# A change to a kernel

A Trainium2 kernel in Tile. Each change is traced through the code before it is run; then its result is given, and at the end why.

## The inputs

From the reference program:

~~~python
D_MODEL = 1024
BATCH = 1
SEQ = 512
DEPTH = 2
GRID_W = 64
CTX_LEN = 256
D_FF = 2816
GLA_HEADS = 4
GLA_DK = 64
GLA_DV = 128
GLA_QK = GLA_HEADS * GLA_DK
GLA_V = GLA_HEADS * GLA_DV
GLA_RANK = 16
GLA_TAU = 16.0
GLA_CHUNK = 64
MLA_HEADS = 4
MLA_D_NOPE = 128
MLA_D_ROPE = 64
MLA_D_V = 128
MLA_D_CQ = 384
MLA_D_CKV = 128
MLA_SCALE = (MLA_D_NOPE + MLA_D_ROPE) ** -0.5
NA_HEADS = 16
NA_HEAD_DIM = 64
NA_KH = 8
NA_KW = 16
ROPE_BASE = 10000.0
Q_BLOCK = 128
EPS = 1e-6
N_EVEN = (DEPTH + 1) // 2
N_ODD = DEPTH // 2
ALPHA = (2 * DEPTH) ** 0.25
BETA = (8 * DEPTH) ** -0.25
EVEN_SIZES = (GLA_QK, GLA_QK, GLA_V, GLA_V, GLA_RANK, GLA_RANK, MLA_D_CQ, MLA_D_CKV, MLA_D_ROPE)
EVEN_OUT_IN = GLA_V + MLA_HEADS * MLA_D_V
NA_WIDTH = NA_HEADS * NA_HEAD_DIM
kernel_name = 'hybrid_gla_mla_natten_macaron_deepnorm'
_drawn_inputs = setup_inputs
def setup_inputs(seed: int = 0) -> dict:
    key = jax.random.key(seed)
    it = iter(list(jax.random.split(key, 32)))
    nrm = lambda shape, scale: jax.random.normal(next(it), shape, jnp.float32) * scale
    D = D_MODEL
    gate_base = jnp.tile(jnp.concatenate([jnp.zeros((2 * D,), jnp.float32), jnp.ones((D,), jnp.float32)]), 3)
    return {
        'x': nrm((BATCH, SEQ, D), 1.0),
        'c': nrm((BATCH, D), 1.0),
        'ctx': nrm((BATCH, CTX_LEN, D), 1.0),
        'c_ctx': nrm((D,), 1.0),
        'ada_w': nrm((DEPTH, D, 9 * D), 0.5 * D ** -0.5),
        'ada_b': gate_base + nrm((DEPTH, 9 * D), 0.02),
        'ffn1_w_in': nrm((DEPTH, D, 2 * D_FF), D ** -0.5),
        'ffn1_w_out': nrm((DEPTH, D_FF, D), BETA * D_FF ** -0.5),
        'ffn2_w_in': nrm((DEPTH, D, 2 * D_FF), D ** -0.5),
        'ffn2_w_out': nrm((DEPTH, D_FF, D), BETA * D_FF ** -0.5),
        'even_w_in': nrm((N_EVEN, D, sum(EVEN_SIZES)), D ** -0.5),
        'gla_wg2_f': nrm((N_EVEN, GLA_RANK, GLA_QK), GLA_RANK ** -0.5),
        'gla_bg_f': nrm((N_EVEN, GLA_QK), 0.5),
        'gla_wg2_b': nrm((N_EVEN, GLA_RANK, GLA_QK), GLA_RANK ** -0.5),
        'gla_bg_b': nrm((N_EVEN, GLA_QK), 0.5),
        'gla_norm_g': 1.0 + nrm((N_EVEN, GLA_DV), 0.02),
        'mla_q_norm_g': 1.0 + nrm((N_EVEN, MLA_D_CQ), 0.02),
        'mla_kv_norm_g': 1.0 + nrm((N_EVEN, MLA_D_CKV), 0.02),
        'mla_w_uq': nrm((N_EVEN, MLA_D_CQ, MLA_HEADS * (MLA_D_NOPE + MLA_D_ROPE)), MLA_D_CQ ** -0.5),
        'mla_w_ukv': nrm((N_EVEN, MLA_D_CKV, MLA_HEADS * (MLA_D_NOPE + MLA_D_V)), MLA_D_CKV ** -0.5),
        'even_w_out': nrm((N_EVEN, EVEN_OUT_IN, D), BETA * EVEN_OUT_IN ** -0.5),
        'na_w_in': nrm((N_ODD, D, 3 * NA_WIDTH), D ** -0.5),
        'na_rpb': nrm((N_ODD, NA_HEADS, 2 * NA_KH - 1, 2 * NA_KW - 1), 0.5),
        'na_w_out': nrm((N_ODD, NA_WIDTH, D), BETA * NA_WIDTH ** -0.5),
    }
def setup_inputs(seed=0):
    import zlib
    import numpy as np
    out = dict(_drawn_inputs(seed))
    spreads = {}
    factors = {'gla_wg2_f': 2.762,
     'gla_wg2_b': 2.682,
     'gla_norm_g': 8.0,
     'mla_q_norm_g': 8.0,
     'mla_kv_norm_g': 8.0,
     'na_rpb': 4.718}
    for name, (base, spread) in spreads.items():
        noise = np.random.default_rng([zlib.crc32(name.encode()), seed]).standard_normal(out[name].shape)
        drawn = base * np.exp(spread * noise) if base else spread * noise
        out[name] = __import__('jax').numpy.asarray(drawn.astype(out[name].dtype))
    for name, factor in factors.items():
        out[name] = (out[name] * factor).astype(out[name].dtype)
    return out
~~~

## The kernel

This version passes the check below. Parts that the changes do not touch are left out, as marked.

~~~python
from contextlib import ExitStack
import numpy as np
import concourse.bass as bass
import concourse.tile as tile
from concourse import mybir
from concourse.masks import make_identity
F32 = mybir.dt.float32
F32R = mybir.dt.float32r
BF16 = mybir.dt.bfloat16
U8 = mybir.dt.uint8
AF = mybir.ActivationFunctionType
ALU = mybir.AluOpType
AX = mybir.AxisListType
D = 1024
S = 512
CTX = 256
GRID_W = 64
ROWS = S // GRID_W
DFF = 2816
NF = DFF // 128
KT = D // 128
ALPHA = 4 ** 0.25
EPS = 1e-6
TAU = 16.0
LEVELS = (64, 32, 16, 8, 4, 2, 1)
LAT = (0, 1, 2, 3)
CTXT = (4, 5)
ALLT = (4, 5, 0, 1, 2, 3)
NEG = -1e30
class Net:
    def __init__(self, tc, a, es):
        self.tc, self.nc, self.a = tc, tc.nc, a
        nc = self.nc
        pool = lambda n, bufs=1, space=None: es.enter_context(
            tc.tile_pool(name=n, bufs=bufs, space=space) if space is not None else tc.tile_pool(name=n, bufs=bufs))
        self.const = pool("const")
        self.small = pool("small", 4)
        self.wp = pool("wp", 3)
        self.xp = pool("xp", 1)
        self.ps = pool("ps", 1, bass.MemoryType.PSUM)
        self.dram = pool("dram", 1, bass.MemoryType.DRAM)
        self.n, self.eo = 0, False
        self.rawpool = (self.wp, "raw", 3)
        c = self.const
        self.ident = c.tile([128, 128], F32, name="ident")
        make_identity(nc, self.ident)
        self.neghalf = c.tile([128, 8], F32, name="neghalf")
        nc.vector.memset(self.neghalf, -0.5)
        self.modt = [c.tile([128, 2, 72], F32, name=f"mod{l}") for l in range(2)]
        self.mod = [[t[:, w] for w in range(2)] for t in self.modt]
        crow = [self.T(self.wp, "raw", 3, [128, 1024])[:1] for w in range(2)]
        for w in range(2):
            nc.scalar.dma_start(crow[w], a["cvec"][w:w + 1])
        self.silT = c.tile([128, 8, 2], F32, name="silT")
        nc.scalar.dma_start(self.silT, a["cvecT"].rearrange("p (k w) -> p k w", w=2))
        self.x = {}
        for i in ALLT:
            src = a["x"][i * 128:(i + 1) * 128] if i < 4 else a["ctx"][(i - 4) * 128:(i - 3) * 128]
            self.x[i] = self.X(name="x")
            nc.gpsimd.dma_start(self.x[i], src)
        self.adab = c.tile([128, 144], F32, name="adab")
        nc.scalar.dma_start(self.adab, a["ada_b"])
        scales = self.adab.rearrange("p (l g c k) -> p (l g) c k", l=2, g=3, c=3)[:, :, 1]
        nc.gpsimd.tensor_scalar(scales, scales, 1.0, 0.0, op0=ALU.add, op1=ALU.add)
        self.sil = c.tile([128, 2, 1024], F32, name="sil")
        ones = self.t2(name="ones")[:1, :128]
        nc.vector.memset(ones, 1.0)
        nc.scalar.activation(self.silT, self.silT, AF.Silu)
        for w in range(2):
            nc.scalar.activation(crow[w], crow[w], AF.Silu)
            for half in range(2):
                ps = self.OQ()
                lo = half * 512
                nc.tensor.matmul(ps, lhsT=ones, rhs=crow[w][:, lo:lo + 512], start=True, stop=True)
                nc.any.tensor_copy(self.sil[:, w, lo:lo + 512], ps)
        self.xd = self.dram.tile([6, 128, 1024], F32, name="xd")
    def loadconst(self):
        nc, a, c = self.nc, self.a, self.const
        ld = lambda n, shape, dt=F32: (lambda t: (nc.scalar.dma_start(t, a[n]), t)[1])(c.tile(shape, dt, name=n))
        self.tri = ld("tri", [128, 256])
        self.swp = ld("swp", [128, 384])
        self.wg = ld("wg", [33, 512])
        self.gn = ld("gn", [128, 128])
        self.qkg = ld("qkg", [128, 4])
        self.mask = c.tile([128, 7, 128], U8, name="mask")
        nc.gpsimd.tensor_copy(self.mask, self.raw(a["mask"], 896)[:, :896].rearrange("p (l t) -> p l t", l=7))
    def nm(self, s):
        self.n += 1
        return f"{s}_{self.n}"
    def T(self, pool, tag, bufs, shape, dt=F32, name=None):
        return pool.tile(list(shape), dt, tag=tag, bufs=bufs, name=self.nm(name or tag))
    def X(self, shape=(128, 1024), dt=F32, name="x"):
        return self.T(self.xp, "X", 6, shape, dt, name)
    def XA(self, shape=(128, 2, 512), dt=F32R, name="xa"):
        return self.T(self.xp, "XA", 8, shape, dt, name)
    def XB(self, shape=(128, 2, 256), dt=F32R, name="xb"):
        return self.T(self.xp, "XB", 8, shape, dt, name)
    def t2(self, shape=(128, 512), dt=F32, name="t2"):
        return self.T(self.xp, "t2", 2, shape, dt, name)
    def MM(self):
        return self.T(self.ps, "mm", 2, [128, 1024])
    def OP(self):
        return self.T(self.ps, "op", 2, [128, 512])
    def OQ(self):
        return self.T(self.ps, "oq", 2, [128, 512])
    def EO(self):
        self.eo = not self.eo
        return self.OP() if self.eo else self.OQ()
    def sm(self, w, name="s"):
        return self.small.tile([128, w], F32, tag=f"{name}{w}", name=self.nm(name))
    def raw(self, src, cols=1024):
        pool, tag, bufs = self.rawpool
        t = self.T(pool, tag, bufs, [128, 1024])
        self.nc.sync.dma_start(t[:, :cols], src)
        return t
    def weight(self, src, cols=1024, pool=None, tag="wi", bufs=4, eng=None):
        t = self.raw(src, cols)
        pool = pool or self.wp
        h = self.T(pool, tag + "H", bufs, [128, 1024], F32R)
        l = self.T(pool, tag + "L", bufs, [128, 1024], F32R)
        self.nc.scalar.copy(h[:, :cols], t[:, :cols])
        (eng or self.nc.vector).tensor_sub(l[:, :cols], t[:, :cols], h[:, :cols].bitcast(F32))
        return h, l
    def mm3(self, out, w, x, start, stop):
        mm = self.nc.tensor.matmul
        mm(out, lhsT=w[0], rhs=x[0], start=start, stop=False)
        mm(out, lhsT=w[0], rhs=x[1], start=False, stop=False)
        self.last = mm(out, lhsT=w[1], rhs=x[0], start=False, stop=stop).ins
    def hl(self, h, l, src):
        self.nc.scalar.copy(h, src)
        self.nc.vector.tensor_sub(l, src, h.bitcast(F32))
    def ada(self, l, j, who=(0, 1)):
        nc = self.nc
        t = self.raw(self.a["ada_w"][l, j])
        for w in who:
            junk = self.T(self.small, "junk", 1, [128, 1024], BF16)
            nc.vector.tensor_tensor_reduce(out=junk, in0=t, in1=self.sil[:, w], scale=1.0, scalar=0.0,
                                           op0=ALU.mult, op1=ALU.add, accum_out=self.mod[l][w][:, j:j + 1])
    def ada_pe(self, l, j, src):
        t = self.raw(src)
        ps = self.OP()
        for k in range(KT):
            self.nc.tensor.matmul(ps[:, :2], lhsT=t[:, k * 128:(k + 1) * 128], rhs=self.silT[:, k], start=k == 0, stop=k == KT - 1)
        self.nc.scalar.copy(self.modt[l][:, :, j], ps[:, :2])
    def bias(self, l, lo, hi, n=2):
        nc = self.nc
        m = self.modt[l][:, :n, lo:hi]
        nc.vector.tensor_add(m, m, self.adab[:, l * 72 + lo:l * 72 + hi].unsqueeze(1).to_broadcast([128, n, hi - lo]))
        if lo // 8 in (2, 8):
            nc.vector.tensor_scalar_mul(m, m, 0.5)
    def ada_jobs(self, l, lo, hi):
        for j in range(lo, hi):
            n = 1 if l == 1 and j >= 40 else 2
            def job(j=j, n=n):
                self.ada(l, j, range(n))
                if j % 8 == 7:
                    self.bias(l, j - 7, j + 1, n)
            yield job
    def gate_row(self, l, chunk, w, pool):
        nc = self.nc
        g = self.T(pool, "gate", 2, [128, 1024])
        for half in range(2):
            ps = self.EO()
            cb = self.t2(name="gcb")
            for k in range(4):
                col = chunk * 8 + half * 4 + k
                cbk = cb[:, k * 128:(k + 1) * 128]
                nc.vector.tensor_copy(cbk, self.mod[l][w][:, col:col + 1].to_broadcast([128, 128]))
                nc.tensor.matmul(ps[:, k * 128:(k + 1) * 128], lhsT=cbk, rhs=self.ident, start=True, stop=True)
            nc.scalar.copy(g[:, half * 512:(half + 1) * 512], ps)
        return g
    def layer_norm(self, x):
        nc = self.nc
        st = self.sm(12, "bst").rearrange("p (a b) -> p a b", a=2)
        for h in range(2):
            nc.vector.bn_stats(st[:, h], x[:, h * 512:(h + 1) * 512])
        mv = self.sm(2, "mv")
        nc.vector.bn_aggr(mv, st)
        r = self.rsqrt(mv[:, 1:2], 1.0)
        nb = self.sm(1, "nb")
        nc.vector.tensor_scalar(nb, mv[:, 0:1], r, -1.0, op0=ALU.mult, op1=ALU.mult)
        nc.scalar.activation(x, x, AF.Identity, bias=nb, scale=r)
    def rsqrt(self, v, scale):
        nc = self.nc
        w = v.shape[-1]
        e = self.sm(w, "rse")
        nc.gpsimd.tensor_scalar(e, v, scale, EPS, op0=ALU.mult, op1=ALU.add)
        r = self.sm(w, "rsr")
        nc.gpsimd.tensor_tensor(r, e, self.neghalf[:, :w], op=ALU.pow)
        return r
    def feature_tile(self, src, k, lat, mods=None, perm=False, bank=None):
        nc = self.nc
        tiles = LAT if lat else CTXT
        n = 128 * len(tiles)
        ps = (bank or self.EO)()
        for j, i in enumerate(tiles):
            nc.tensor.transpose(ps[:, j * 128:(j + 1) * 128], src(i), self.ident)
        hl = (self.XA if lat else self.XB)(name="xT")
        if mods is None:
            self.hl(hl[:, 0], hl[:, 1], ps[:, :n])
            return hl
        t = self.t2(name="fmt")[:, :n]
        l, w, sh = mods
        m = self.mod[l][w]
        kw = dict(func=AF.Identity, scale=m[:, (sh + 1) * 8 + k:(sh + 1) * 8 + k + 1],
                  bias=m[:, sh * 8 + k:sh * 8 + k + 1])
        if perm:
            v = ps.rearrange("p (r c) -> p r c", r=ROWS)
            nc.scalar.activation(t[:, 64:].rearrange("p (c r) -> p r c", r=ROWS), v[:, :, :56], **kw)
            nc.scalar.activation(t[:, :64].rearrange("p (c r) -> p r c", r=ROWS), v[:, :, 56:], **kw)
        else:
            nc.scalar.activation(t, ps[:, :n], **kw)
        self.hl(hl[:, 0], hl[:, 1], t)
        return hl
    def feature_major(self, lat, mods, perm=False):
        x = self.x
        return [self.feature_tile(lambda i: x[i][:, k * 128:(k + 1) * 128], k, lat, mods, perm) for k in range(KT)]
    def ffn(self, l, which, with_ctx, jobs=(), first=None):
        nc, a = self.nc, self.a
        jobs = list(jobs)
        sh = 0 if which == 1 else 6
        win, wout = a[f"ffn{which}_w_in"][l], a[f"ffn{which}_w_out"][l]
        xc, xl = [], []
        tiles = ALLT if with_ctx else LAT
        gates = {}
        groups, f = [], 0
        for g in (2, 2, 3, 3, 3, 3, 3, 3):
            groups.append(list(range(f, f + g)))
            f += g
        hT, wo = {}, {}
        x = self.x
        def feature(k, lat):
            (xl if lat else xc).append(self.feature_tile(lambda i: x[i][:, k * 128:(k + 1) * 128], k, lat, (l, 0 if lat else 1, sh),
                                                           bank=self.OP if with_ctx else None))
        def glu(g, u, n):
            sg = self.T(fp, "sg", 2, [128, 512])[:, :n]
            nc.scalar.activation(sg, g, AF.Silu)
            nc.vector.tensor_mul(sg, u, sg)
            hl = self.T(fp, f"hT{n}", 4, [128, 2, n], F32R)
            self.hl(hl[:, 0], hl[:, 1], sg)
            return hl
        def weights(f, eng=None):
            w = [self.weight(win[f, hk], eng=eng) for hk in range(2)]
            return lambda k, gu: [p[:, (k % 4) * 256 + gu * 128:(k % 4) * 256 + gu * 128 + 128] for p in w[k // 4]]
        def part(ws, k, gu, ps, lat, mixed=False):
            n = 512 if lat else 256
            t = (xl if lat else xc)[k]
            self.mm3(ps[:, gu * n:(gu + 1) * n], ws(k, gu), (t[:, 0], t[:, 1]),
                     k == 0 and not (mixed and gu), k == KT - 1 and not (mixed and not gu))
        def act(f, pc, pl):
            hT[f] = {}
            if with_ctx:
                hT[f]["c"] = glu(pc[:, :256], pc[:, 256:], 256)
            hT[f]["l"] = glu(pl[:, :512], pl[:, 512:], 512)
        def outweights(fs):
            for f in fs:
                if f not in wo:
                    wo[f] = self.weight(wout[f], 1024, fp, "wo", 3)
        def start(fs):
            wide = self.rawpool
            if first:
                pool = es.enter_context(self.tc.tile_pool(name="first", bufs=1))
                self.rawpool = (pool, "fraw", 12)
            ws = [weights(f) for f in fs] if not first else None
            pc = [self.OQ() for f in fs] if with_ctx else [None] * len(fs)
            pl = [self.MM() for f in fs]
            for stage in ((False, True),) if first else ((False,), (True,)):
                for k in range(KT):
                    if first:
                        first(k)
                    parts = [lat for lat in stage if lat or with_ctx]
                    for lat in parts:
                        feature(k, lat)
                    if ws is None:
                        ws = [weights(f, nc.gpsimd) for f in fs]
                    for lat in parts:
                        for n in range(len(fs)):
                            for gu in range(2):
                                part(ws[n], k, gu, (pl if lat else pc)[n], lat, not lat)
            self.rawpool = wide
            return pc, pl
        def inproj(f, between):
            pc = self.OQ() if with_ctx else None
            pl = self.MM()
            for hk in range(2):
                w = self.weight(win[f, hk])
                if hk == 0:
                    between()
                ws = lambda k, gu: [p[:, (k % 4) * 256 + gu * 128:(k % 4) * 256 + gu * 128 + 128] for p in w]
                for lat in (False, True) if with_ctx else (True,):
                    for k in range(4 * hk, 4 * hk + 4) if not lat else (None,):
                        for gu in range(2):
                            for kk in range(4 * hk, 4 * hk + 4) if lat else (k,):
                                part(ws, kk, gu, pl if lat else pc, lat, not lat)
            act(f, pc, pl)
        def outproj(gi):
            fs = groups[gi]
            outweights(fs)
            if not gates:
                with self.tc.issue_after(self.last):
                    gates["l"] = self.gate_row(l, sh + 2, 0, fp)
                    if with_ctx:
                        gates["c"] = self.gate_row(l, sh + 2, 1, fp)
            for i in tiles:
                for half in range(2):
                    ps = self.EO()
                    for n, f in enumerate(fs):
                        h = hT[f]["l"] if i < 4 else hT[f]["c"]
                        o = (i % 4) * 128
                        hs = [h[:, p, o:o + 128] for p in range(2)]
                        self.mm3(ps, hs, [p[:, half * 512:(half + 1) * 512] for p in wo[f]], n == 0, n == len(fs) - 1)
                    hv = slice(half * 512, (half + 1) * 512)
                    t = self.T(fp, "y", 2, [128, 512])
                    nc.vector.tensor_mul(t, ps, gates["l" if i < 4 else "c"][:, hv])
                    eng = nc.gpsimd if gi < len(groups) - 1 else nc.vector
                    eng.tensor_add(self.x[i][:, hv], self.x[i][:, hv], t)
                if gi == len(groups) - 1:
                    self.layer_norm(self.x[i])
        head = 8 if first else 0
        per = -(-(len(jobs) - head) // (NF - 4))
        with ExitStack() as es:
            acc = start(groups[0])
        with self.tc.tile_pool(name=self.nm("ffn"), bufs=1) as fp:
            for f in groups[0]:
                act(f, acc[0][f], acc[1][f])
            for i in tiles:
                nc.gpsimd.tensor_scalar(x[i], x[i], ALPHA, 0.0, op0=ALU.mult, op1=ALU.add)
            for gi, fs in enumerate(groups[1:]):
                for f in fs:
                    n = per if gi else head // 2
                    def work(m):
                        for _ in range(m):
                            if jobs:
                                jobs.pop(0)()
                    inproj(f, lambda: work(n // 2))
                    if gi:
                        outweights([f])
                    work(n - n // 2)
                    if f == (fs[-1] if first and not gi else fs[0]):
                        outproj(gi)
            outproj(len(groups) - 1)
    def tokpart(self, tl, tc_, k, i):
        t, o = (tl, i * 128) if i < 4 else (tc_, (i - 4) * 128)
        return [t[k][:, p, o:o + 128] for p in range(2)]
    def feat_product(self, parts, tl, tc_, ks):
        ps = self.MM()
        for lo, n, t in ((0, 512, tl), (512, 256, tc_)):
            for j, k in enumerate(ks):
                self.mm3(ps[:, lo:lo + n], parts[j], (t[k][:, 0], t[k][:, 1]), j == 0, j == len(ks) - 1)
        return ps[:, :768]
    def token_major(self, src, tl, tc_, evac, tiles):
        acc = {}
        big = None
        for n, i in enumerate(tiles):
            if i < 4:
                if i % 2 == 0:
                    big = self.MM()
                acc[i] = big[:, (i % 2) * 512:(i % 2) * 512 + 512]
            else:
                acc[i] = self.OQ()
        for c in range(4):
            w = self.weight(src[c])
            for i in tiles:
                for kk in range(2):
                    k = 2 * c + kk
                    self.mm3(acc[i], self.tokpart(tl, tc_, k, i), [p[:, kk * 512:(kk + 1) * 512] for p in w],
                             k == 0, k == KT - 1)
        for i in tiles:
            evac(i, acc[i])
    def token_major_last(self, src, tl, tc_, evac, tiles):
        w = [self.weight(src[c]) for c in range(4)]
        for i in tiles:
            ps = self.EO()
            for k in range(KT):
                self.mm3(ps, self.tokpart(tl, tc_, k, i), [p[:, (k % 2) * 512:(k % 2) * 512 + 512] for p in w[k // 2]],
                         k == 0, k == KT - 1)
            evac(i, ps)
    def spill(self, tiles):
        for i in tiles:
            self.nc.gpsimd.dma_start(self.xd[i], self.x[i])
        self.x = {}
    def mixer_out(self, src, tl, tc_, l, tiles):
        nc = self.nc
        with self.tc.tile_pool(name=self.nm("mo"), bufs=1) as mp:
            with self.tc.issue_after(self.last):
                gates = {0: self.gate_row(l, 5, 0, mp)}
                if tc_ is not None:
                    gates[1] = self.gate_row(l, 5, 1, mp)
            y = {}
            def evac(half):
                def f(i, ps):
                    if half == 0:
                        y[i] = self.X(name="x")
                    hv = slice(half * 512, (half + 1) * 512)
                    nc.vector.tensor_mul(y[i][:, hv], ps, gates[i // 4][:, hv])
                    if half:
                        xr = self.raw(self.xd[i])
                        nc.vector.scalar_tensor_tensor(y[i], xr, ALPHA, y[i], op0=ALU.mult, op1=ALU.add)
                        self.layer_norm(y[i])
                        self.x[i] = y[i]
                return f
            self.token_major(src[0], tl, tc_, evac(0), tiles)
            self.token_major_last(src[1], tl, tc_, evac(1), tiles)
    def even(self):
        nc, a, tc = self.nc, self.a, self.tc
        xc = self.feature_major(False, (0, 1, 3))
        xl = self.feature_major(True, (0, 0, 3))
        self.spill(ALLT)
        with tc.tile_pool(name="ev", bufs=1) as ep:
            sr = {i: self.T(ep, "sr", 6, [128, 512]) for i in range(6)}
            kr = (self.T(ep, "krl", 1, [128, 2, 512], F32R), self.T(ep, "krc", 1, [128, 2, 256], F32R))
            with tc.tile_pool(name="gla", bufs=1) as gp:
                T3 = lambda name: self.T(gp, "T3", 14, [128, 768], F32, name)
                def fm(m):
                    w = self.weight(a["even_fm"][m])
                    return self.feat_product([[p[:, k * 128:(k + 1) * 128] for p in w] for k in range(KT)], xl, xc, range(KT))
                lr = T3("lrkr")
                nc.scalar.copy(lr, fm(4))
                nc.vector.memset(lr[32:33, :], 1.0)
                bc = self.gla_gates(gp, lr, T3, sr)
                q, k = [], []
                for p in range(2):
                    t = T3("gq")
                    nc.scalar.mul(t, fm(p), 64 ** -0.5)
                    q.append(t)
                    t = T3("gk")
                    nc.scalar.copy(t, fm(2 + p))
                    k.append(t)
                self.rope_key(lr, T3, kr)
                v = [self.X([128, 2, 512], name="gv") for _ in range(3)]
# ... lines 431 to 434 left out
                def evac_c(i, ps):
                    nc.scalar.copy(cn[i], ps)
                    ss = self.sm(2, "ss")
                    sq = self.t2(name="sq")
                    nc.scalar.activation(sq[:, :384], ps[:, :384], AF.Square, accum_out=ss[:, 0:1])
                    nc.scalar.activation(sq[:, 384:], ps[:, 384:], AF.Square, accum_out=ss[:, 1:2])
                    rq = self.rsqrt(ss[:, 0:1], 1.0 / 384)
                    rk = self.rsqrt(ss[:, 1:2], 1.0 / 128)
                    nc.vector.tensor_scalar_mul(cn[i][:, :384], cn[i][:, :384], rq)
                    nc.vector.tensor_scalar_mul(cn[i][:, 384:], cn[i][:, 384:], rk)
                self.token_major(a["even_tm"][0], xl, xc, lambda i, ps: nc.scalar.copy(v[i], ps), ALLT)
                gnb = self.gn.unsqueeze(1).to_broadcast([128, 4, 128])
                def evac_r(i, ps):
                    nc.scalar.activation(sr[i], ps, AF.Silu)
                    s4 = sr[i].rearrange("p (h d) -> p h d", h=4)
                    nc.gpsimd.tensor_mul(s4, s4, gnb)
                self.token_major(a["even_tm"][1], xl, xc, evac_r, ALLT)
                for p in range(2):
                    self.gla_out(gp, T3, p, q[p], k[p], bc[p], att[p], v, sr)
                self.token_major(a["even_tm"][2], xl, xc, evac_c, ALLT)
            with tc.tile_pool(name="mla", bufs=1) as mp:
                om = self.mla(mp, cn, kr)
                tc_ = [self.feature_tile(lambda i: sr[i][:, kk * 128:(kk + 1) * 128], kk, False) for kk in range(4)]
                tl = [self.feature_tile(lambda i: sr[i][:, kk * 128:(kk + 1) * 128], kk, True) for kk in range(4)]
                for h in range(4):
                    t = self.XB(name="xT")
                    self.hl(t[:, 0], t[:, 1], om[h][:, 512:])
                    tc_.append(t)
                    t = self.XA(name="xT")
                    self.hl(t[:, 0], t[:, 1], om[h][:, :512])
                    tl.append(t)
        self.mixer_out(a["even_out"], tl, tc_, 0, ALLT)
    def rope_key(self, lrkr, T3, kr):
        nc = self.nc
        ps = self.MM()
        for lo, n in ((0, 512), (512, 256)):
            nc.tensor.matmul(ps[:, lo:lo + n], lhsT=self.swp[64:128, 128:256], rhs=lrkr[64:128, lo:lo + n],
                             start=True, stop=True)
        t = T3("krt")
        nc.scalar.copy(t, ps[:, :768])
        self.rope(t, kr)
    def rope(self, t, dst):
        nc = self.nc
        sw = self.OP()
        nc.tensor.matmul(sw, lhsT=self.swp[:, 0:128], rhs=t[:, :512], start=True, stop=True)
        cs = self.raw(self.a["cossin"])
        m = self.t2(name="rp")
        nc.vector.tensor_mul(m, sw, cs[:, 512:])
        nc.vector.tensor_mul(t[:, :512], t[:, :512], cs[:, :512])
        nc.vector.tensor_add(t[:, :512], t[:, :512], m)
        self.hl768(t, dst)
    def hl768(self, t, dst):
        for d, lo, n in ((dst[0], 0, 512), (dst[1], 512, 256)):
            self.hl(d[:, 0], d[:, 1], t[:, lo:lo + n])
        return dst
    def gla_gates(self, gp, lr, T3, tmp):
# ... lines 491 to 493 left out
        for i in range(6):
            ps = self.OP()
            nc.tensor.matmul(ps, lhsT=lr[0:33, i * 128:(i + 1) * 128], rhs=self.wg[0:33, :], start=True, stop=True)
            nc.scalar.activation(e[i], ps, AF.Abs)
            mn[i] = self.X([128, 512], name="gmin")
            nc.vector.tensor_scalar_min(mn[i], ps, 0.0)
            nc.scalar.activation(e[i], e[i], AF.Exp, scale=-1.0)
        for i in range(6):
            nc.scalar.activation(e[i], e[i], AF.Ln, bias=1.0)
            nc.vector.tensor_sub(mn[i], mn[i], e[i])
            cp = self.OP()
            for p in range(2):
                for d in range(2):
                    c = (p * 2 + d) * 128
                    nc.tensor.matmul(cp[:, c:c + 128], lhsT=mn[i][:, d * 256 + p * 128:d * 256 + p * 128 + 128],
                                     rhs=self.tri[:, d * 128:(d + 1) * 128], start=True, stop=True)
            for p in range(2):
                for d in range(2):
# ... lines 512 to 514 left out
    def gla_levels(self, T3, q, k, bc):
        nc = self.nc
        b, c = bc
        blk = lambda t, w: t.rearrange("p (n t) -> p n t", t=w)
        att = [T3("att").rearrange("p (c t) -> p c t", t=128) for _ in range(2)]
        def operands(h):
# ... lines 521 to 539 left out
        for lev, h in enumerate(hs):
# ... lines 541 to 543 left out
            for lo, n in ((0, 4), (4, 2)):
                for s in range(2):
                    rows = slice(s * 64, (s + 1) * 64)
                    ps = self.OP()
                    for i in range(lo, lo + n):
                        tok = slice(i * 128, (i + 1) * 128)
                        nc.tensor.matmul(ps[:, (i - lo) * 128:(i - lo + 1) * 128], lhsT=se[rows, tok], rhs=me[rows, tok],
                                         start=True, stop=True)
                    src = ps[:, :n * 128].rearrange("p (c t) -> p c t", t=128)
                    dst = att[s][:, lo:lo + n]
                    if h == 0:
                        nc.scalar.copy(dst, src)
                    else:
                        nc.vector.copy_predicated(dst, self.mask[:, lev - 1].unsqueeze(1).to_broadcast([128, n, 128]), src)
        return att
    def gla_out(self, gp, T3, p, q, k, bc, att, v, sr):
# ... lines 560 to 649 left out
        def products(h):
            qn, kn = [self.hl768(self.feat_product(pt, cl, cc, ks),
                                 (self.X([128, 2, 512], F32R), self.T(mp, "qkc", 4, [128, 2, 256], F32R)))
                      for pt, ks in (([[p[:, h * 128:(h + 1) * 128] for p in wq[kk]] for kk in range(3)], (0, 1, 2)),
                                     ([[p[:, h * 128:(h + 1) * 128] for p in wkv]], (3,)))]
            vp = self.MM()
            for i in range(6):
                self.mm3(vp[:, i * 128:(i + 1) * 128], self.tokpart(cl, cc, 3, i), [p[:, 512 + h * 128:512 + (h + 1) * 128] for p in wkv],
                         True, True)
            v = [self.T(mp, "v", 4, [128, 768], F32R) for _ in range(2)]
            self.hl(v[0], v[1], vp[:, :768])
            return qn, kn, v
# ... lines 662 to 709 left out
    def odd(self):
        nc, a = self.nc, self.a
        xc = self.feature_major(False, (1, 1, 3))
        xl = self.feature_major(True, (1, 0, 3), True)
        self.spill(LAT)
        with self.tc.tile_pool(name="na", bufs=1) as mp:
            o = [self.T(mp, "oT", 8, [128, 512]) for _ in range(8)]
            vq = {}
            def vproj(qd):
                w = [self.weight(a["na_v"][qd, c]) for c in range(2)]
                v = [self.X([128, 2, 2, 256], F32R, name="nv") for _ in range(3)]
                v = {i: v[i // 2][:, i % 2] for i in range(6)}
                for tiles in (CTXT, LAT):
                    ps = self.MM()
                    for n, i in enumerate(tiles):
                        for k in range(KT):
                            self.mm3(ps[:, n * 256:(n + 1) * 256], self.tokpart(xl, xc, k, i),
                                     [p[:, (k % 4) * 256:(k % 4) * 256 + 256] for p in w[k // 4]], k == 0, k == KT - 1)
                        self.hl(v[i][:, 0], v[i][:, 1], ps[:, n * 256:(n + 1) * 256])
                vq[qd] = v
            def qkproj(hp):
# ... lines 731 to 741 left out
                w = self.weight(a["na_fm"][8 + hp])
                ps = self.feat_product([[p[:, k * 128:(k + 1) * 128] for p in w] for k in range(KT)], xl, xc, range(KT))
                kk = self.hl768(ps, (self.T(mp, "kl", 2, [128, 2, 512], F32R), self.T(mp, "kc", 2, [128, 2, 256], F32R)))
                return q, q3, kk[0], kk[1]
            cur, bias, pts = {}, {}, {}
            def scores(hp, i, s):
                q, q3, kl, kc = cur[hp]
                rows = slice(s * 64, (s + 1) * 64)
                if i == 0:
                    bias[hp, s] = self.raw(a["na_bias"][hp * 2 + s], 768)
                qh = [q[rows, x, 64 + i * 128:192 + i * 128] for x in range(2)] if i < 3 else [q3[rows, x] for x in range(2)]
                sp = self.OP()
                if i < 3:
                    self.mm3(sp[:, 0:256], qh, [kl[rows, x, i * 128:i * 128 + 256] for x in range(2)], True, True)
                else:
                    self.mm3(sp[:, 0:128], qh, [kl[rows, x, 384:512] for x in range(2)], True, True)
                    self.mm3(sp[:, 128:256], qh, [kl[rows, x, 0:128] for x in range(2)], True, True)
                self.mm3(sp[:, 256:512], qh, [kc[rows, x] for x in range(2)], True, True)
                var = (0, 1, 1, 2)[i]
                e = self.T(mp, "e", 4, [128, 512])
                mx = self.sm(2, "nmx")
                nc.vector.tensor_tensor_reduce(out=e[:, :256], in0=sp[:, :256], in1=bias[hp, s][:, var * 256:(var + 1) * 256],
                                               scale=1.0, scalar=NEG, op0=ALU.add, op1=ALU.max, accum_out=mx[:, 0:1])
                nc.vector.reduce_max(out=mx[:, 1:2], in_=sp[:, 256:], axis=AX.X)
                nm = self.sm(1, "nm")
                nc.vector.tensor_scalar(nm, mx[:, 0:1], mx[:, 1:2], -1.0, op0=ALU.max, op1=ALU.mult)
                su = self.sm(2, "nsu")
                nc.scalar.activation(e[:, :256], e[:, :256], AF.Exp, bias=nm, scale=1.0, accum_out=su[:, 0:1])
# ... lines 770 to 775 left out
            def turn(hp, i, s, e):
                if s == 0:
                    pts[hp, i] = self.T(mp, "pt", 2, [128, 2, 4, 2, 128], F32R)
                pt = pts[hp, i]
                tp = self.OQ()
                for j in range(4):
                    nc.tensor.transpose(tp[:, j * 128:(j + 1) * 128], e[:, j * 128:(j + 1) * 128], self.ident)
                self.hl(pt[:, 0, :, s], pt[:, 1, :, s], tp.rearrange("p (j t) -> p j t", j=4))
            def values(hp, i):
                v, pt = vq[hp // 2], pts[hp, i]
                op = self.OQ()
                for j, kt in enumerate((i, (i + 1) % 4, 4, 5)):
                    self.mm3(op[:, :256], [v[kt][:, x, (hp % 2) * 128:(hp % 2) * 128 + 128] for x in range(2)],
                             [pt[:, x, j].rearrange("p s t -> p (s t)") for x in range(2)], j == 0, j == 3)
                for s in range(2):
                    rows = slice(s * 64, (s + 1) * 64)
                    src = op[rows, s * 128:(s + 1) * 128].rearrange("p (c r) -> p c r", r=ROWS)
                    nc.scalar.copy(o[hp][rows].rearrange("p (r c) -> p c r", r=ROWS)[:, i * 16:(i + 1) * 16], src)
            vproj(0)
            cur[0] = qkproj(0)
            units = [(hp, i, s) for hp in range(8) for i in range(4) for s in range(2)]
            es = {}
            for n in range(len(units) + 3):
                if n < len(units):
                    hp, i, s = units[n]
                    es[n] = scores(hp, i, s)
                    if i == 3 and s and hp < 7:
                        if hp % 2:
                            vproj(hp // 2 + 1)
                        cur[hp + 1] = qkproj(hp + 1)
                if 2 <= n < len(units) + 2:
                    turn(*units[n - 2], es.pop(n - 2))
                if n >= 3 and units[n - 3][2]:
                    values(*units[n - 3][:2])
            self.x = {}
            tl = []
            for hp in range(8):
                t = self.XA(name="xT")
                self.hl(t[:, 0], t[:, 1], o[hp])
                tl.append(t)
        self.mixer_out(a["na_out"], tl, None, 1, LAT)
    def run(self, out):
        nc = self.nc
        def first(k):
            if k % 2:
                self.ada(0, k)
            else:
                self.ada_pe(0, k, self.a["ada_n"][k // 2])
            self.ada(0, 8 + k)
            pair = self.modt[0][:, :, k:k + 9:8]
            nc.vector.tensor_add(pair, pair, self.adab[:, k:k + 9:8].unsqueeze(1).to_broadcast([128, 2, 2]))
        self.ffn(0, 1, True, self.ada_jobs(0, 16, 72), first)
        self.loadconst()
        self.even()
        self.ffn(0, 2, True, self.ada_jobs(1, 0, 72))
        self.ffn(1, 1, True)
        self.odd()
        self.ffn(1, 2, False)
        for i in LAT:
            nc.sync.dma_start(out[i * 128:(i + 1) * 128], self.x[i])
def build(tc, a, out):
    with ExitStack() as es:
        Net(tc, a, es).run(out)
def layout(inp):
    f = np.float32
    C = np.ascontiguousarray
    d = {}
    d["x"] = C(inp["x"][0])
    d["ctx"] = C(inp["ctx"][0])
    cv = np.stack([np.asarray(inp["c"][0]), np.asarray(inp["c_ctx"])])
    d["cvec"] = C(cv)
    d["ada_w"] = C(np.swapaxes(inp["ada_w"], 1, 2).reshape(2, 72, 128, D))
    d["cvecT"] = C(cv.reshape(2, 8, 128).transpose(2, 1, 0).reshape(128, 16))
    d["ada_n"] = C(inp["ada_w"][0, :, :1024].reshape(8, 128, 8, 128).transpose(2, 1, 0, 3)[::2].reshape(4, 128, 1024))
    d["ada_b"] = C(inp["ada_b"].reshape(144, 128).T)
    for n in (1, 2):
        w = inp[f"ffn{n}_w_in"].reshape(2, 2, 4, 128, 2, NF, 128)
        d[f"ffn{n}_w_in"] = C(w.transpose(0, 5, 1, 3, 2, 4, 6).reshape(2, NF, 2, 128, 1024))
        d[f"ffn{n}_w_out"] = C(inp[f"ffn{n}_w_out"].reshape(2, NF, 128, 1024))
    def feat(w):
        return w.reshape(KT, 128, w.shape[1] // 128, 128).transpose(2, 1, 0, 3).reshape(-1, 128, 1024)
    def tok(w):
        return w.reshape(4, 2, 128, w.shape[1] // 512, 512).transpose(3, 0, 2, 1, 4).reshape(-1, 4, 128, 1024)
# ... lines 859 to 862 left out
    d["even_tm"] = C(tok(np.concatenate([w[:, 512:1536], w[:, 1568:2080]], 1)))
    d["even_out"] = C(tok(inp["even_w_out"][0]))
    uq = inp["mla_w_uq"][0].reshape(384, 4, 192)
    uq = np.concatenate([uq[:, :, :128].reshape(384, 512), uq[:, :, 128:][:, :, dei].reshape(384, 256)], 1)
# ... lines 867 to 874 left out
    d["wg"] = wg
    d["gn"] = C(np.broadcast_to(inp["gla_norm_g"][0][None], (128, 128)))
    d["qkg"] = C(np.concatenate([inp["mla_q_norm_g"][0].reshape(3, 128), inp["mla_kv_norm_g"][0].reshape(1, 128)]).T)
    w = inp["na_w_in"][0]
# ... lines 879 to 884 left out
    for vi, (qb, kb) in enumerate((((0, 1), (7, 0, 1, 2)), ((2, 3), (1, 2, 3, 4)), ((6, 7), (5, 6, 7, 0)))):
        place = lambda blocks: [(b * 8 + c, r) for b in blocks for c in range(8) for r in range(8)]
        for qi, (c, r) in enumerate(place(qb)):
            start = min(max(c - 8, 0), GRID_W - 16)
# ... lines 889 to 892 left out
    j = np.arange(128)
    d["tri"] = C(np.concatenate([(j[:, None] <= j[None]), (j[:, None] >= j[None])], 1).astype(f) / f(TAU))
    mask = np.stack([(j[:, None] // (2 * h) == j[None] // (2 * h)) & (j[:, None] // h != j[None] // h) for h in LEVELS], 1)
    d["mask"] = C(mask.reshape(128, 896).astype(f))
    r = j % 64
# ... lines 898 to 903 left out
    inv = (f(10000.0) ** (-np.arange(16, dtype=f) / f(16))).astype(f)
    ang = np.concatenate([(t // GRID_W).astype(f)[:, None] * inv, (t % GRID_W).astype(f)[:, None] * inv], 1).T
    cos, sin = np.cos(ang), np.sin(ang)
    d["cossin"] = C(np.concatenate([np.tile(cos, (4, 1)), np.tile(np.concatenate([-sin, sin]), (2, 1))], 1).astype(f))
    return d
def kernel(**inputs):
    import concourse.bacc as bacc
    from concourse.bass_utils import run_bass_kernel_spmd
    arrays = layout({k: np.asarray(v) for k, v in inputs.items()})
    nc = bacc.Bacc("TRN2", target_bir_lowering=False, num_devices=1)
    named = {f"in_{k}_dram": v for k, v in arrays.items()}
    aps = {k: nc.dram_tensor(f"in_{k}_dram", v.shape, mybir.dt.from_np(v.dtype), kind="ExternalInput").ap()
           for k, v in arrays.items()}
    out = nc.dram_tensor("out_0_dram", (S, D), F32, kind="ExternalOutput").ap()
# ... lines 918 to 922 left out
~~~

## The check

Each version is built for the chip and then run in the instruction-level simulator with its race detector on. The run must end, and the outputs must be finite and agree with the reference within bounds. A version can fail by a data race, a semaphore race, a deadlock, NaN or inf, wrong values, a read of memory that it has not written, or a refusal by the build. The simulator fills memory that was never written with NaN and refuses most reads of bytes that still belong to an earlier tile. Tile gives a tile its slot at its first write; tiles of one tag take their slots in the order in which the code first writes them, while other ready work may be reordered; a deadlock over slots is found when the kernel is built.

## Change 1, to the kernel above

~~~diff
--- before.py
+++ after.py
@@ -74,8 +74,8 @@
                 nc.tensor.matmul(ps, lhsT=ones, rhs=crow[w][:, lo:lo + 512], start=True, stop=True)
                 nc.any.tensor_copy(self.sil[:, w, lo:lo + 512], ps)
         self.xd = self.dram.tile([6, 128, 1024], F32, name="xd")
-    def loadconst(self):
-        nc, a, c = self.nc, self.a, self.const
+    def loadconst(self, c):
+        nc, a = self.nc, self.a
         ld = lambda n, shape, dt=F32: (lambda t: (nc.scalar.dma_start(t, a[n]), t)[1])(c.tile(shape, dt, name=n))
         self.tri = ld("tri", [128, 256])
         self.swp = ld("swp", [128, 384])
@@ -129,9 +129,13 @@
     def hl(self, h, l, src):
         self.nc.scalar.copy(h, src)
         self.nc.vector.tensor_sub(l, src, h.bitcast(F32))
-    def ada(self, l, j, who=(0, 1)):
-        nc = self.nc
-        t = self.raw(self.a["ada_w"][l, j])
+    def ada(self, l, j, who=(0, 1), pool=None):
+        nc = self.nc
+        if pool is None:
+            t = self.raw(self.a["ada_w"][l, j])
+        else:
+            t = self.T(pool, "araw", 2, [128, 1024])
+            nc.sync.dma_start(t, self.a["ada_w"][l, j])
         for w in who:
             junk = self.T(self.small, "junk", 1, [128, 1024], BF16)
             nc.vector.tensor_tensor_reduce(out=junk, in0=t, in1=self.sil[:, w], scale=1.0, scalar=0.0,
@@ -151,8 +155,8 @@
     def ada_jobs(self, l, lo, hi):
         for j in range(lo, hi):
             n = 1 if l == 1 and j >= 40 else 2
-            def job(j=j, n=n):
-                self.ada(l, j, range(n))
+            def job(pool, j=j, n=n):
+                self.ada(l, j, range(n), pool)
                 if j % 8 == 7:
                     self.bias(l, j - 7, j + 1, n)
             yield job
@@ -331,13 +335,13 @@
                     def work(m):
                         for _ in range(m):
                             if jobs:
-                                jobs.pop(0)()
+                                jobs.pop(0)(fp)
                     inproj(f, lambda: work(n // 2))
                     if gi:
                         outweights([f])
-                    work(n - n // 2)
                     if f == (fs[-1] if first and not gi else fs[0]):
                         outproj(gi)
+                    work(n - n // 2)
             outproj(len(groups) - 1)
     def tokpart(self, tl, tc_, k, i):
         t, o = (tl, i * 128) if i < 4 else (tc_, (i - 4) * 128)
@@ -407,6 +411,7 @@
         xl = self.feature_major(True, (0, 0, 3))
         self.spill(ALLT)
         with tc.tile_pool(name="ev", bufs=1) as ep:
+            self.loadconst(ep)
             sr = {i: self.T(ep, "sr", 6, [128, 512]) for i in range(6)}
             kr = (self.T(ep, "krl", 1, [128, 2, 512], F32R), self.T(ep, "krc", 1, [128, 2, 256], F32R))
             with tc.tile_pool(name="gla", bufs=1) as gp:
@@ -825,7 +830,6 @@
             pair = self.modt[0][:, :, k:k + 9:8]
             nc.vector.tensor_add(pair, pair, self.adab[:, k:k + 9:8].unsqueeze(1).to_broadcast([128, 2, 2]))
         self.ffn(0, 1, True, self.ada_jobs(0, 16, 72), first)
-        self.loadconst()
         self.even()
         self.ffn(0, 2, True, self.ada_jobs(1, 0, 72))
         self.ffn(1, 1, True)
~~~

### Trace

1. Hunks in order.
 - `loadconst(self, c)`: the pool becomes an argument. tri, swp, wg, gn, qkg and mask no longer live in `const`.
 - `ada(..., pool=None)`: with a pool, the weight row lands in tag "araw", 2 slots of [128, 1024] F32, loaded by `nc.sync.dma_start`. Otherwise it uses `raw`, as before.
 - `ada_jobs`: `job(pool, j=j, n=n)` passes its pool on.
 - `ffn`: `jobs.pop(0)(fp)`, and `work(n - n // 2)` moves from before the `outproj(gi)` test to after it.
 - `even`: `self.loadconst(ep)` comes first inside pool "ev".
 - `run`: `self.loadconst()` is removed between the first ffn and `even`.

2. Constants under a new lifetime: is any of them read outside "ev"? `tri` and `wg` are read in `gla_gates`, `gn` in `evac_r`, `swp` in `rope_key` and `rope`, and `mask` in `gla_levels`. All printed uses lie inside `with tc.tile_pool(name="ev", bufs=1) as ep:`, and the "mla" pool is nested in it as well. The reads in left-out lines (mla, qkproj) cannot be settled here. The printed writers run before the printed readers: `self.loadconst(ep)` is the first statement of the block. `loadconst` still goes through `self.raw(a["mask"], 896)`, and `rawpool` is back on `wp` because `start` ends with `self.rawpool = wide`. The names are set on the same attributes, so no printed read misses its bytes.

3. Legality of the moved cast: `nc.gpsimd.tensor_copy(self.mask, ...)` has SBUF on both sides, and GpSimd may touch SBUF. The operands are the same as before the move. That closes.

4. Slots of "araw": can two slots hang? Each job first writes its tile by DMA, and one or two `tensor_tensor_reduce` instructions read it right after. The third job's DMA waits for the first job's Vector reads, and those need only the DMA and `self.sil`. No later tile is needed for the release, so no cycle forms. The sync queue carries the other raw loads, and they too are freed by their own copies and subtracts.

5. Space in the "ffn" pool, in bytes per partition.
 - const without the six constants: ident 512, neghalf 32, modt 1152, silT 64, adab 576, sil 8192, giving 10528.
 - wp: raw 12288, wiH 16384, wiL 16384, giving 45056.
 - xp: X 24576, XA 32768, XB 16384, t2 4096, giving 77824.
 - fp: sg 4096, hT512 16384, hT256 8192, woH and woL 24576, gate 8192, y 4096, giving 65536. The new araw adds 8192, giving 73728.
 - small: junk 2048, bst 4 x 64 = 256, and eight printed narrow tags at 4 x 32 = 1024, giving 3328.
 The sum is 210464. The Trainium skill's SBUF page gives about 208 KiB usable on trn2, leaving about 2,400 bytes. Left-out small tags cost 128 each, so about eighteen more would fit. The constants that left `const` gave back 1024 + 1536 + 2048 + 512 + 32 + 896 = 6048, so the net growth is 2144. It is tight but fits on the printed lines.

6. The moved `work`: which columns does `outproj(0)` need? In the first ffn `sh` is 0, so `gate_row(l, sh + 2, ...)` reads chunk 2. `col = chunk * 8 + half * 4 + k` gives 16 to 23, for w = 0 and w = 1. Their writers are jobs, since `ada_jobs(0, 16, 72)` starts at j = 16. `first(k)` writes only columns k and 8 + k, that is 0 to 15.

7. Trips by hand for the first ffn. `head = 8` and `groups[1] = [2, 3]`. At gi = 0, n = `head // 2` = 4 and n // 2 = 2.
 - f = 2: `inproj` calls `between`, running jobs 16 and 17. The test `f == fs[-1]` compares 2 with 3 and is false. Then `work(2)` runs 18 and 19.
 - f = 3: `between` runs 20 and 21. The test is true, so `outproj(0)` is traced now. Only after it does `work(2)` run 22 and 23.
 In the earlier order that last `work(2)` preceded `outproj(0)`, and all eight columns plus the bias of job 23 were in place.

8. Is any other writer of columns 22 and 23 earlier? `modt` gets no memset. `ada_pe` and `ada` in `first` stop at column 15, and the `pair` add touches columns k and k + 8 only. `bias(0, 16, 24)` comes with job 23, also later. So the two columns are unwritten when `nc.vector.tensor_copy(cbk, self.mod[l][w][:, col:col + 1].to_broadcast([128, 128]))` is traced for half = 1, k = 2 and 3.

9. Could scheduling put jobs 22 and 23 in front? The dependency is taken from program order: the copy precedes the `accum_out` write in the trace, so the write becomes a write-after-read successor of the copy. A data edge from 22 and 23 to the copy does not exist. `issue_after(self.last)` adds only an edge from an older matmul. The read therefore happens first on every schedule.

10. What the read returns: `modt[0]` sits in `const`, allocated first in `__init__` and never released, so its columns 22 and 23 hold no earlier tile's data. They were never written and carry the NaN fill. The copy reads them. The matmul with `self.ident` would then spread NaN over columns 768 to 1023 of the gate, and `self.x` after it. Columns 16 to 21 would lack `ada_b` and the 0.5 factor, which is a finite error as well. The first event is the read itself.

11. Later trips. At gi ≥ 1 of this ffn, `per` = ceil(48 / 18) = 3, so one job runs in `between` and two after. 18 trips of 3 cover the 48 jobs left, and the gates are cached by `if not gates`. Everything for chunks 3 to 8 is done before `even`. In `ffn(0, 2)` head is 0, so n = 0 at gi = 0, and its gates use mod[0] columns 64 to 71, which are finished. Those places hold.

12. Weighing: space is tight but adds up, the slots turn over, and the printed constants are written before use. The certain fault is the `gate_row` read of two never-written modulation columns in the first `outproj(0)`. The forecast is that the run stops, or is marked, for a read of unwritten memory. The NaN it carries is the consequence, and would be the label if only the value were noticed.

Verdict before the run: it reads memory that it has not written, or goes out of bounds (chance of passing: 3 in 100).

### Result

The version read memory that it had not written, or went out of bounds.

~~~text
RuntimeError: Attempt to read data for sbuf tensor mod0_79 (id: 8) accessed memory that's uninitialized
~~~

## Trying a fix

Steps 7 to 10 found it: `mod0_79` is `modt[0]`, whose columns 22 and 23 the first `gate_row` copies before jobs 22 and 23. The repair must trace `work(n - n // 2)` before `outproj(0)` only while gi is 0; later trips can keep the moved order.

~~~diff
--- before.py
+++ after.py
@@ -340,7 +340,10 @@
                     if gi:
                         outweights([f])
+                    else:
+                        work(n - n // 2)
                     if f == (fs[-1] if first and not gi else fs[0]):
                         outproj(gi)
-                    work(n - n // 2)
+                    if gi:
+                        work(n - n // 2)
             outproj(len(groups) - 1)
     def tokpart(self, tl, tc_, k, i):
~~~

Jobs 16 to 23 and their bias now all precede `outproj(0)`, so every gate column is written. Later trips still take 18 times 3 jobs for the 48 left. No tile is added, so the pool total stays as it was when the simulator was reached. The remaining risk is a read of a moved constant after "ev" on a left-out line, or a later fault that this stop hid; both look unlikely. Chance of passing: 90 in 100.

The patched version passed the check.

The pass confirms that the moved first-trip jobs were the fault, and that the moved constants, the "araw" tiles and the later `work` order pass alongside; none was tested alone. The patched version was not run on a chip. The patch cures the fault and gives up only the new order at gi = 0, of which jobs 22 and 23 alone matter. Running all n jobs in `between` on that trip would also serve. The count in the try is loose: the later trips offer room for 18 times 3 jobs, but the 48 left are used up after 16 of them.

## Why change 1 failed

The deciding rule is in the code's order: Tile takes a dependency from the order of tracing, so a read can wait only for a writer traced before it. Before the change, `work(n - n // 2)` ahead of the `outproj(gi)` test gave the first gates all of chunk 2, with `bias(0, 16, 24)` applied.

A chip would be harmed as well (not run): leftover SBUF bytes would become gate values, and columns 16 to 21 would lack `ada_b` and the 0.5 factor.

The trace in hindsight. Steps 6 to 9 decided it, and step 10 took it on to the read that the run reported. Step 4 is false in "those need only the DMA and `self.sil`": each reduce also writes `junk`, one slot in `small`, freed by the preceding Vector reduce, so its finding of no cycle stands. The other numbers recount, 210464 bytes among them.

Step 2 rested partly on left-out lines of `mla` and `qkproj`, and step 5 on unseen small tags. The patched version keeps `loadconst(ep)` and the "araw" tiles and passed, so the run found no bad read of a moved constant and the space sufficed. No second fault showed.

To carry over. When queued jobs that write a tile are moved past a consumer in tracing order, list the columns that the consumer reads on each trip and count which jobs have been traced by then.
